# Re-timing of the attention, gMLP, output-projection and modulation steps, a fused gate norm, and a pad tile

A Trainium2 kernel in Tile, reviewed for correctness before it was run.

## The reference

~~~python
import jax, jax.numpy as jnp
from jax import lax
import numpy as np
D_MODEL = 1024
BATCH = 1
SEQ = 512
DEPTH = 1
D_MIX = D_MODEL
N_HEADS = 8
N_KV_HEADS = 2
HEAD_DIM = 64
D_ATTN = N_HEADS * HEAD_DIM
D_KV = N_KV_HEADS * HEAD_DIM
WINDOW = 128
BLOCK = 128
D_GMLP = D_MIX - D_ATTN
CHUNK = 128
N_GMLP_GROUPS = 8
GMLP_GROUP_DIM = D_GMLP // N_GMLP_GROUPS
D_IN = D_ATTN + 2 * D_KV + 2 * D_GMLP
N_EXPERTS = 16
CAPACITY_FACTOR = 2
D_FF_EXPERT = 2816
EPS = 1e-6
MASK_VALUE = -1e30
kernel_name = "hymba_ec_hybrid_encoder_block"
def rms_norm(x, g):
    xf = x.astype(jnp.float32)
    y = xf * lax.rsqrt(jnp.mean(xf * xf, axis=-1, keepdims=True) + EPS)
    return (y * g.astype(jnp.float32)).astype(x.dtype)
def layer_norm(x, g, b):
    xf = x.astype(jnp.float32)
    mu = jnp.mean(xf, axis=-1, keepdims=True)
    xc = xf - mu
    y = xc * lax.rsqrt(jnp.mean(xc * xc, axis=-1, keepdims=True) + EPS)
    return (y * g.astype(jnp.float32) + b.astype(jnp.float32)).astype(x.dtype)
def modulate(h, shift, scale):
    return h * (1 + scale[:, None, :]) + shift[:, None, :]
def alibi_slopes(n):
    return jnp.exp2(-8.0 * jnp.arange(1, n + 1, dtype=jnp.float32) / n)
def windowed_gqa(q, k, v, sink):
    b, s = q.shape[:2]
    nb = s // BLOCK
    g = N_HEADS // N_KV_HEADS
    qb = q.reshape(b, nb, BLOCK, N_KV_HEADS, g, HEAD_DIM)
    def band(t):
        tp = jnp.pad(t, ((0, 0), (BLOCK, BLOCK), (0, 0), (0, 0)))
        tp = tp.reshape(b, nb + 2, BLOCK, N_KV_HEADS, HEAD_DIM)
        return jnp.concatenate([tp[:, :-2], tp[:, 1:-1], tp[:, 2:]], axis=2)
    kb, vb = band(k), band(v)
    scores = jnp.einsum('bnqkgd,bnskd->bnkgqs', qb, kb).astype(jnp.float32) * (HEAD_DIM ** -0.5)
    blk = jnp.arange(nb)[:, None] * BLOCK
    q_pos = blk + jnp.arange(BLOCK)[None, :]
    k_pos = blk - BLOCK + jnp.arange(3 * BLOCK)[None, :]
    dist = jnp.abs(q_pos[:, :, None] - k_pos[:, None, :])
    valid = (dist <= WINDOW) & (k_pos[:, None, :] >= 0) & (k_pos[:, None, :] < s)
    slopes = alibi_slopes(N_HEADS).reshape(N_KV_HEADS, g)
    scores = scores - slopes[:, :, None, None] * dist[None, :, None, None].astype(jnp.float32)
    scores = jnp.where(valid[None, :, None, None], scores, MASK_VALUE)
    sink_l = sink.astype(jnp.float32).reshape(N_KV_HEADS, g)[:, :, None]
    m = jnp.maximum(scores.max(axis=-1), sink_l)
    p = jnp.exp(scores - m[..., None])
    denom = p.sum(axis=-1) + jnp.exp(sink_l - m)
    probs = (p / denom[..., None]).astype(v.dtype)
    out = jnp.einsum('bnkgqs,bnskd->bnqkgd', probs, vb)
    return out.reshape(b, s, D_ATTN)
def spatial_gating(u, v, ln_g, ln_b, w_s, b_s):
    b, s = v.shape[:2]
    nb = s // CHUNK
    vn = layer_norm(v, ln_g, ln_b).reshape(b, nb, CHUNK, N_GMLP_GROUPS, GMLP_GROUP_DIM)
    z = jnp.einsum('gts,bnsgc->bntgc', w_s, vn) + b_s.T[:, :, None]
    return u * z.reshape(b, s, D_GMLP)
def expert_choice_ffn(h, w_router, w_gate, w_up, w_down):
    b, s, d = h.shape
    cap = CAPACITY_FACTOR * s // N_EXPERTS
    aff = jax.nn.softmax((h @ w_router).astype(jnp.float32), axis=-1)
    gates, idx = lax.top_k(jnp.swapaxes(aff, 1, 2), cap)
    xs = jax.vmap(lambda hb, ib: hb[ib])(h, idx)
    hid = jax.nn.silu(jnp.einsum('becd,edf->becf', xs, w_gate)) * jnp.einsum('becd,edf->becf', xs, w_up)
    out = jnp.einsum('becf,efd->becd', hid, w_down) * gates[..., None].astype(h.dtype)
    return jax.vmap(lambda ob, ib: jnp.zeros((s, d), h.dtype).at[ib.reshape(-1)].add(ob.reshape(-1, d)))(out, idx)
def setup_inputs(seed: int = 0) -> dict:
    key = jax.random.key(seed)
    ks = jax.random.split(key, 24)
    nrm = jax.random.normal
    L, D = DEPTH, D_MODEL
    return {
        "x": nrm(ks[0], (BATCH, SEQ, D), jnp.float32),
        "c": nrm(ks[1], (BATCH, D), jnp.float32),
        "w_ada": nrm(ks[2], (L, D, 6 * D), jnp.float32) * (0.5 * D ** -0.5),
        "b_ada": 0.01 * nrm(ks[3], (L, 6 * D), jnp.float32),
        "norm_pre_mix": 1.0 + 0.1 * nrm(ks[4], (L, D), jnp.float32),
        "norm_post_mix": 1.0 + 0.1 * nrm(ks[5], (L, D), jnp.float32),
        "w_in": nrm(ks[6], (L, D, D_IN), jnp.float32) * D ** -0.5,
        "sink": 0.5 * nrm(ks[7], (L, N_HEADS), jnp.float32),
        "sgu_ln_g": 1.0 + 0.1 * nrm(ks[8], (L, D_GMLP), jnp.float32),
        "sgu_ln_b": 0.01 * nrm(ks[9], (L, D_GMLP), jnp.float32),
        "w_s": nrm(ks[10], (L, N_GMLP_GROUPS, CHUNK, CHUNK), jnp.float32) * CHUNK ** -0.5,
        "b_s": 1.0 + 0.1 * nrm(ks[11], (L, N_GMLP_GROUPS, CHUNK), jnp.float32),
        "norm_out_attn": 1.0 + 0.1 * nrm(ks[12], (L, D_ATTN), jnp.float32),
        "norm_out_gmlp": 1.0 + 0.1 * nrm(ks[13], (L, D_GMLP), jnp.float32),
        "w_out": nrm(ks[14], (L, D_MIX, D), jnp.float32) * D_MIX ** -0.5,
        "norm_pre_ffn": 1.0 + 0.1 * nrm(ks[15], (L, D), jnp.float32),
        "norm_post_ffn": 1.0 + 0.1 * nrm(ks[16], (L, D), jnp.float32),
        "w_router": nrm(ks[17], (L, D, N_EXPERTS), jnp.float32) * D ** -0.5,
        "w_gate": nrm(ks[18], (L, N_EXPERTS, D, D_FF_EXPERT), jnp.float32) * D ** -0.5,
        "w_up": nrm(ks[19], (L, N_EXPERTS, D, D_FF_EXPERT), jnp.float32) * D ** -0.5,
        "w_down": nrm(ks[20], (L, N_EXPERTS, D_FF_EXPERT, D), jnp.float32) * D_FF_EXPERT ** -0.5,
    }
def reference(x, c, w_ada, b_ada, norm_pre_mix, norm_post_mix, w_in, sink, sgu_ln_g, sgu_ln_b,
              w_s, b_s, norm_out_attn, norm_out_gmlp, w_out, norm_pre_ffn, norm_post_ffn,
              w_router, w_gate, w_up, w_down):
    b, s, _ = x.shape
    for l in range(DEPTH):
        mod = jax.nn.silu(c) @ w_ada[l] + b_ada[l]
        shift1, scale1, gate1, shift2, scale2, gate2 = jnp.split(mod, 6, axis=-1)
        h = modulate(rms_norm(x, norm_pre_mix[l]), shift1, scale1)
        proj = h @ w_in[l]
        q, k, v, zg = jnp.split(proj, [D_ATTN, D_ATTN + D_KV, D_ATTN + 2 * D_KV], axis=-1)
        attn = windowed_gqa(q.reshape(b, s, N_HEADS, HEAD_DIM),
                            k.reshape(b, s, N_KV_HEADS, HEAD_DIM),
                            v.reshape(b, s, N_KV_HEADS, HEAD_DIM), sink[l])
        u, vg = jnp.split(jax.nn.gelu(zg), 2, axis=-1)
        gm = spatial_gating(u, vg, sgu_ln_g[l], sgu_ln_b[l], w_s[l], b_s[l])
        mix = jnp.concatenate([rms_norm(attn, norm_out_attn[l]), rms_norm(gm, norm_out_gmlp[l])], axis=-1)
        x = x + gate1[:, None, :] * rms_norm(mix @ w_out[l], norm_post_mix[l])
        h2 = modulate(rms_norm(x, norm_pre_ffn[l]), shift2, scale2)
        y = expert_choice_ffn(h2, w_router[l], w_gate[l], w_up[l], w_down[l])
        x = x + gate2[:, None, :] * rms_norm(y, norm_post_ffn[l])
    return x
_drawn_inputs = setup_inputs
def setup_inputs(seed=0):
    import zlib
    import numpy as np
    out = dict(_drawn_inputs(seed))
    spreads = {}
    factors = {'sink': 6.305, 'sgu_ln_b': 17.039}
    for name, (base, spread) in spreads.items():
        noise = np.random.default_rng([zlib.crc32(name.encode()), seed]).standard_normal(out[name].shape)
        drawn = base * np.exp(spread * noise) if base else spread * noise
        out[name] = __import__('jax').numpy.asarray(drawn.astype(out[name].dtype))
    for name, factor in factors.items():
        out[name] = (out[name] * factor).astype(out[name].dtype)
    return out
~~~

## The kernel before

This version passed the check below.

Parts that the change does not touch are left out, as marked.

~~~python
from contextlib import ExitStack
import concourse.bass as bass
import concourse.tile as tile
from concourse import mybir
from concourse._compat import with_exitstack
F32 = mybir.dt.float32
F32R = mybir.dt.float32r
BF16 = mybir.dt.bfloat16
I32 = mybir.dt.int32
AF = mybir.ActivationFunctionType
OP = mybir.AluOpType
P = 128
S, D = 512, 1024
NB = S // P
KD = D // P
NH, NKV, HD = 8, 2, 64
DA = NH * HD
DKV = NKV * HD
DG = D - DA
NG = 8
DIN = DA + 2 * DKV + 2 * DG
NE = 16
FF = 2816
FH = FF // 2
CAP = 2 * S // NE
EPS = 1e-6
N1, N2, N3, N4 = 6, 3, 3, 1
_SET = dict(dynamic_dma_scratch_size=1024)
NJ = FH // P
LAG = 2
LAST = ((0, 512, (0, 2, 4, 6, 8, 10, 11)), (512, 256, (0, 4, 8, 11)), (768, 256, (0, 4, 8, 11)))
WPL = {0: 1, 1: 5, 2: 3, 3: 0}
ORDER = (0,) * N1 + (1,) * N2 + (2,) * N3 + (3,) * N4
XK = len(ORDER) - KD
SEQ = "d0 m1 q0 d1 m2 d2 m3 q1 d3 m4 q2 d4 m5 q3 d5 m6 q4 d6 m7 a0 q5 d7 a1 q6 a2 q7 a3"
M3 = (8, 8, 9, 9, 11)
GS, RS = 20, 21
HIP = (1, 3, 5, 7)
ZC = (5, 6, 10, 12)
XC = (10, 13, 18, 21)
OWS = (5, 6, 4, 4)
TINY = 2.0 ** -126
ALPHA = (2 / 3) ** 0.2
GUESS = 520466879.0
@with_exitstack
def encoder_block(ctx, tc, x, c, w_ada, b_ada, norm_pre_mix, norm_post_mix, w_in, sink, sgu_ln_g,
                  sgu_ln_b, w_s, b_s, norm_out_attn, norm_out_gmlp, w_out, norm_pre_ffn,
                  norm_post_ffn, w_router, w_gate, w_up, w_down, out):
    nc = tc.nc
    cp = ctx.enter_context(tc.tile_pool(name="cp", bufs=1))
    rs = ctx.enter_context(tc.tile_pool(name="rs", bufs=2))
    sl = ctx.enter_context(tc.tile_pool(name="sl", bufs=N1))
    ps = ctx.enter_context(tc.tile_pool(name="ps", bufs=8, space=bass.MemoryType.PSUM))
    def phase(name, side, bufs=1):
        st = ExitStack()
        return st, st.enter_context(tc.tile_pool(name=name, bufs=bufs, side=side, reuse_waits="tile"))
    closeE, ea = phase("early", "left")
    closeA, at = phase("att", "right")
    def slot(shape, name="s"):
        return sl.tile([P] + shape, F32, name=name, tag="slot")
    def place(i, shape, dt, name):
        return cp.tile([P] + shape, dt, name=name, tag=f"place{i}")
    def bank(name="b"):
        return ps.tile([P, 512], F32, name=name, tag="bank")
    def rows_of(ap):
        return ap.rearrange("(k p) f -> p k f", p=P)
    def by_row(v):
        return v.rearrange("(k p) -> k p", p=P)
    prm = ea.tile([P, 2, P], F32, name="prm")
    col, prows = {}, {}
    def params(i, lst):
        row = 0
        for nm, ap, n in lst:
            nc.sync.dma_start(prm[row:row + n, i], ap)
            col[nm] = (i, row)
            row += n
        prows[i] = row
        return row
    np0 = params(0, (("c", by_row(c[0]), 8), ("ba", by_row(b_ada[0]), 48), ("npm", by_row(norm_pre_mix[0]), 8)))
    x_sb = cp.tile([P, NB, D], F32, name="x_sb")
    for b in range(NB):
        nc.sync.dma_start(x_sb[:, b, :], x[0, b * P:(b + 1) * P, :])
    ada = w_ada[0].rearrange("(k p) (m f) -> p k m f", p=P, m=6)
    wq = []
    for k in range(KD):
        t = slot([FF], name="wq")
        a = t[:, :2048].rearrange("p (s k w) -> p s k w", k=KD, s=2)
        for m in range(2):
            nc.sync.dma_start(a[:, m], ada[:, :, m, k * P:(k + 1) * P])
        nc.sync.dma_start(t[:, 2048:], w_in[0, k * P:(k + 1) * P, 0:768])
        wq.append((a, t[:, 2048:]))
    w_gu = {}
    def load_gu(s, i):
        lo = 1280 if s == "g" else 768
        t = slot([4, 512], name="wi") if i else place("gu".index(s), [4, 512], F32, "wi")
        nc.sync.dma_start(t, rows_of(w_in[0, i * 512:(i + 1) * 512, lo:lo + 512]))
        w_gu[s, i] = t
    def more_loads():
        nonlocal wsT, lng, lnb, wst, nsink, wr
        n1 = params(1, (("npf", by_row(norm_pre_ffn[0]), 8), ("pom", by_row(norm_post_mix[0]), 8),
                         ("pof", by_row(norm_post_ffn[0]), 8), ("nog", by_row(norm_out_gmlp[0]), 4), ("bs", b_s[0], 8)))
        col["noa"] = (1, n1)
        for g in range(2):
            nc.sync.dma_start(prm[n1:n1 + 4, 1, g * HD:(g + 1) * HD],
                              norm_out_attn[0, g * 256:(g + 1) * 256].rearrange("(j d) -> j d", d=HD))
        prows[1] = n1 + 4
        nsink = at.tile([P, NH], F32, name="nsink")
        nc.sync.dma_start(nsink, sink.to_broadcast([P, NH]))
        wr = cp.tile([P, KD, NE], F32, name="wr")
        nc.sync.dma_start(wr, w_router[0].rearrange("(k p) e -> p k e", p=P))
        sgu = ea.tile([P, 2 * D], F32, name="sgu")
        wsT, lng, lnb = sgu[:, :D].rearrange("p (g t) -> p g t", g=NG), sgu[:, D:D + DG], sgu[:, D + DG:]
        nc.sync.dma_start(lng, sgu_ln_g.to_broadcast([P, DG]))
        nc.sync.dma_start(lnb, sgu_ln_b.to_broadcast([P, DG]))
    def load_wst():
        nonlocal wst
        wst = slot([NG, P], name="wst")
        nc.sync.dma_start(wst, w_s[0].rearrange("g t s -> t g s"))
    wsT = lng = lnb = wst = nsink = wr = None
    ident = cp.tile([P, P], F32, name="ident")
    nc.gpsimd.memset(ident, 0.0)
    nc.gpsimd.affine_select(out=ident, in_=ident, compare_op=OP.not_equal, fill=1.0, base=0,
                            pattern=[[-1, P]], channel_multiplier=1)
    ones = cp.tile([P, 1], F32, name="ones")
    nc.gpsimd.memset(ones, 1.0)
    iota64 = cp.tile([P, CAP], F32, name="iota64")
    nc.gpsimd.iota(iota64, pattern=[[1, CAP]], base=0, channel_multiplier=0,
                   allow_small_or_imprecise_dtypes=True)
    before = cp.tile([P, 3 * P + S], BF16, name="before")
    nc.gpsimd.memset(before, 0.0)
    nc.gpsimd.affine_select(out=before, in_=before, compare_op=OP.is_ge, fill=-TINY, base=-3 * P,
                            pattern=[[1, 3 * P + S]], channel_multiplier=-1)
    dist = at.tile([P, 3 * P], BF16, name="dist")
    qs = cp.tile([P, 4], F32, name="qs")
    for h in range(NH):
        nc.gpsimd.memset(qs[h // 4 * 64:h // 4 * 64 + 64, h % 4:h % 4 + 1], -HD ** -0.5 * 2.0 ** (h + 1))
    wsp = cp.tile([P, KD, 32], F32, name="wsp")
    nc.gpsimd.memset(wsp, 0.0)
    fold = cp.tile([P, NE], F32, name="fold")
    def t2k(shape, dt=F32, name="t2"):
        return ea.tile([P] + shape, dt, name=name, tag="t2", bufs=3)
    def make_dist():
        d, neg = t2k([3 * P]), t2k([3 * P])
        nc.gpsimd.iota(d, pattern=[[1, 3 * P]], base=-P, channel_multiplier=-1,
                       allow_small_or_imprecise_dtypes=True)
        nc.gpsimd.tensor_scalar(neg, d, -1.0, 0.0, op0=OP.mult, op1=OP.add)
        nc.vector.tensor_tensor(dist, d, neg, op=OP.max)
        nc.gpsimd.affine_select(out=dist, in_=dist, compare_op=OP.is_ge, fill=256e30, base=0,
                                pattern=[[1, 3 * P]], channel_multiplier=-1)
        nc.gpsimd.affine_select(out=dist, in_=dist, compare_op=OP.is_ge, fill=256e30, base=2 * P,
                                pattern=[[-1, 3 * P]], channel_multiplier=1)
    def rsqrt(dst, h, n):
        i = rs.tile([P, n], I32, name="rs_i", tag=f"rs_i{min(n, 2)}", bufs=2 if n == 1 else 1)
        nc.vector.tensor_scalar(i, h.bitcast(I32), -0.5, GUESS, op0=OP.mult, op1=OP.add)
        y = i.bitcast(F32)
        t = rs.tile([P, n], F32, name="rs_t", tag=f"rs_t{min(n, 2)}", bufs=2 if n == 1 else 1)
        def square():
            if n == 1:
                nc.vector.scalar_tensor_tensor(t, y, h, y, op0=OP.mult, op1=OP.mult)
            else:
                nc.vector.tensor_tensor(t, y, y, op=OP.mult)
                nc.vector.tensor_tensor(t, t, h, op=OP.mult)
        square()
        p = rs.tile([P, n], F32, name="rs_p", tag=f"rs_y{min(n, 2)}")
        nc.vector.scalar_tensor_tensor(p, t, 5 / 3 / ALPHA ** 2, t, op0=OP.add, op1=OP.mult)
        z = rs.tile([P, n], F32, name="rs_y", tag=f"rs_y{min(n, 2)}")
# ... lines 167 to 172 left out
    pc = [cp.tile([P, 64], F32, name=f"pc{i}") for i in range(2)]
# ... lines 174 to 181 left out
    cs = cp.tile([P, 8], F32, name="cs")
# ... lines 183 to 188 left out
    junk = ea.tile([P, D], BF16, name="junk")
    ssx = cp.tile([P, NB], F32, name="ssx")
    rx = cp.tile([P, NB], F32, name="rx")
    xT = [place(i, [4, S], F32, "xT") for i in range(2)]
    rxb = ea.tile([P, S], F32, name="rxb")
    def x_cols(b):
        for i in range(2):
# ... lines 196 to 200 left out
            if b < NB - 1:
                nc.vector.tensor_copy(o, v)
            else:
                nc.scalar.activation(o, v, AF.Copy)
    def x_rsqrt(b0, b1):
# ... lines 206 to 213 left out
    s1 = cp.tile([P, 8], F32, name="s1")
    sh1 = cp.tile([P, 8], F32, name="sh1")
    hhp = [place(i, [2, S], F32R, "hh") for i in "az"] + [place(3, [4, S], F32R, "hh")]
    hlp = [place(4 + i, [4, S], F32R, "hl") for i in range(2)]
    hh = [hhp[k // 2][:, k % 2] if k < 4 else hhp[2][:, k - 4] for k in range(KD)]
    hl = [hlp[k // 4][:, k % 4] for k in range(KD)]
    def mod_rows(pm, col, w, n, first, last):
        for j in range(4):
# ... lines 222 to 228 left out
    def mod1_rows(k):
        pm = bank("pm")
        for kk in range(0, KD, 2):
            for j in range(4):
                nc.tensor.matmul(pm[32 * j:32 * j + 32, :P], cs[:, kk + j % 2:kk + j % 2 + 1].to_broadcast([P, 32]),
                                 wq[k][0][:, j // 2, kk + j % 2], start=(kk == 0), stop=(kk == KD - 2),
                                 tile_position=(0, 32 * j))
        rows = rs.tile([P, P], F32, name="rows", bufs=1)
        nc.vector.tensor_copy(rows, pm[:, :P])
        m = mod_cols(rows, P)[:, 0]
        ms = rs.tile([P, 2], F32, name="ms")
# ... lines 240 to 244 left out
    def modulate(k):
        hf = t2k([S])
        nc.vector.scalar_tensor_tensor(hf, xT[k // 4][:, k % 4], s1[:, k:k + 1], rxb, op0=OP.mult, op1=OP.mult)
        nc.scalar.activation(hh[k], hf, AF.Identity, bias=sh1[:, k:k + 1])
        nc.vector.scalar_tensor_tensor(hl[k], hf, sh1[:, k:k + 1], hh[k].bitcast(F32), op0=OP.add, op1=OP.subtract)
    def wparts():
        return (ea.tile([P, 640], F32R, name="wh", bufs=3), ea.tile([P, 640], F32R, name="wl", bufs=3))
    def split(hi, lo, src):
        nc.scalar.activation(hi, src, AF.Copy)
        nc.gpsimd.tensor_tensor(lo, src, hi.bitcast(F32), op=OP.subtract)
    def mm3(o, ah, al, bh, bl, start, stop):
        nc.tensor.matmul(o, ah, bh, start=start, stop=False)
# ... lines 257 to 259 left out
    def qkv(k):
# ... lines 261 to 267 left out
        for m in range(6):
            h, l, c0 = (wh, wl, m * P) if m < 4 else (vh, vl, (m - 4) * P)
            mm3(qkp[m], h[:, c0:c0 + P], l[:, c0:c0 + P], hh[k], hl[k], k == 0, k == KD - 1)
    G0 = cp.tile([P, D], F32, name="G0")
    mods = cp.tile([P, 4, 8], F32, name="mods")
    g1c, sh2, s2, g2c = (mods[:, i] for i in range(4))
    rb = cp.tile([P, NE], F32, name="rb")
    acc = {}
    def mod2(i, kk):
        t = slot([2, D], name="ada2")
        nc.sync.dma_start(t, ada[:, 2 * kk:2 * kk + 2, 2 + i])
        if kk == 0:
            acc[i] = (ea if i < 2 else at).tile([P, D], F32, name="racc")
        for r in range(2):
            k = 2 * kk + r
            if k == 0:
                nc.vector.tensor_scalar(acc[i], t[:, r], cs[:, k:k + 1], None, op0=OP.mult)
            else:
                nc.vector.scalar_tensor_tensor(acc[i], t[:, r], cs[:, k:k + 1], acc[i], op0=OP.mult, op1=OP.add)
    def mod2_cols(i):
        pm = bank("pm2")
        mod_rows(pm, ones, acc[i].rearrange("p (j w) -> p j w", j=4), 256, True, True)
        rows = at.tile([P, 256], F32, name="rows2", tag="pT", bufs=2)
# ... lines 291 to 297 left out
        elif i == 2:
            nc.vector.tensor_tensor(s2, s2, pcol("npf", 0, 8), op=OP.mult)
            pb = bank("pb")
            for k in range(KD):
                mod_rows(pb, sh2[:, k:k + 1], wr[:, k:k + 1].to_broadcast([P, 4, NE]), NE, k == 0, k == KD - 1)
            nc.vector.tensor_scalar(rb, pb[:, :NE], -1.0, None, op0=OP.mult)
            nc.vector.scalar_tensor_tensor(wsp[:, :, :NE], wr, -1.0, s2.unsqueeze(2).to_broadcast([P, KD, NE]),
                                           op0=OP.mult, op1=OP.mult)
        elif i == 3:
# ... lines 307 to 320 left out
    def emit(what, k):
# ... lines 322 to 325 left out
        elif what == "q":
            if k == KD - 1:
                for i in range(2):
                    p = bank()
# ... lines 330 to 339 left out
            elif k == 6:
                load_gu("g", 1)
        else:
            mod2(0, k)
    emit("m", 0)
# ... lines 345 to 353 left out
    qk = at.tile([P, 5, S], F32, name="qk")
# ... lines 355 to 358 left out
    v_sb = at.tile([P, NB, DKV], F32, name="v_sb")
    vT = t2k([S])
    nc.vector.tensor_copy(vT, qkp[5])
    vn = place(0, [NB, DG], F32, "vn")
    us = []
    probs, po = {}, {}
    def attn_scores(n, j):
# ... lines 366 to 368 left out
        pr = at.tile([P, 2, 3 * P + 1], F32, name="pr", bufs=LAG + 2)
        nc.gpsimd.tensor_copy(pr[:, :, w], nsink.rearrange("p (g j) -> p j g", j=4)[:, j])
        m = rs.tile([P, 2], F32, name="am", bufs=3)
        dn = rs.tile([P, 2], F32, name="dn", bufs=3)
# ... lines 373 to 383 left out
        for g in range(2):
            nc.gpsimd.tensor_scalar(pr[:, g, :w], pr[:, g, :w], dn[:, g:g + 1], 0.0, op0=OP.mult, op1=OP.add)
        probs[n, j] = pr
    pTs = {}
    def attn_out(n, j):
        k0, k1 = max(0, n - 1), min(NB, n + 2)
        nk = k1 - k0
        if j == 0 or (n, j) == (NB - 1, 2):
            po[n, j] = bank("po")
        else:
            po[n, j] = po[n, j - 1]
        for g in range(2):
            if j % 2 == 0:
                pTs[g] = at.tile([P, 3, 2, P], F32, name="pT", tag="pT", bufs=2)
            pt = bank("ptr")
            for i in range(nk):
                nc.tensor.transpose(pt[:, i * P:(i + 1) * P], probs[n, j][:, g, i * P:(i + 1) * P], ident)
            o, v = pTs[g][:, :nk, j % 2], pt[:, :nk * P].rearrange("p (i q) -> p i q", i=nk)
            if g:
                nc.vector.tensor_copy(o, v)
            else:
                nc.scalar.activation(o, v, AF.Copy)
        if j % 2:
            for i in range(nk):
                for g in range(2):
                    nc.tensor.matmul(po[n, j][g * HD:(g + 1) * HD, (j - 1) * P:(j + 1) * P],
                                     v_sb[:, k0 + i, g * HD:(g + 1) * HD], pTs[g][:, i].rearrange("p j q -> p (j q)"),
                                     start=(i == 0), stop=(i == nk - 1))
    mix = {}
    def mix_parts(b, i):
        if (b, i) not in mix:
            mix[b, i] = place("az"[i], [2, 4 * P], F32R, "mix")
        return mix[b, i][:, 0], mix[b, i][:, 1]
    sqs, pva = {}, {}
    rav = cp.tile([P, 3, NB], F32, name="rav")
    ra, rz, vg = (rav[:, i] for i in range(3))
    def attn_end(n, j0, j1):
        mh, ml = mix_parts(n, 0)
        c, p = slice(j0 * P, j1 * P), po[n, j0]
        nc.scalar.activation(mh[:, c], p[:, c], AF.Copy)
        nc.vector.tensor_tensor(ml[:, c], p[:, c], mh[:, c].bitcast(F32), op=OP.subtract)
        if j0 == 0:
            sqs[n] = at.tile([P, S], F32, name="sq") if n < NB - 1 else place("z", [S], F32, "sq")
        nc.scalar.activation(sqs[n][:, c], p[:, c], AF.Square)
    def attn_var(n):
        sq = sqs[n]
        p = bank("pva")
        for j in range(4):
            nc.tensor.matmul(p[:, 0:1], sq[:, j * P:(j + 1) * P], ones, start=(j == 0), stop=(j == 3))
        v = rs.tile([P, 1], F32, name="vv")
        nc.vector.tensor_scalar(v, p[:, 0:1], -0.5 / DA, -0.5 * EPS, op0=OP.mult, op1=OP.add)
        rsqrt(ra[:, n:n + 1], v, 1)
    def gate_norm():
        mv = rs.tile([P, NB, 2], F32, name="mv", bufs=1)
        for b in range(NB):
            st = rs.tile([P, 6], F32, name="st")
            nc.vector.bn_stats(st, vn[:, b])
            nc.vector.bn_aggr(mv[:, b], st)
        h = rs.tile([P, NB], F32, name="hv", bufs=1)
        nc.vector.tensor_scalar(h, mv[:, :, 1], EPS, -0.5, op0=OP.add, op1=OP.mult)
        r = rs.tile([P, NB], F32, name="rln", bufs=1)
        rsqrt(r, h, NB)
        for b in range(NB):
            v = vn[:, b]
            nc.vector.tensor_scalar(v, v, mv[:, b, 0:1], r[:, b:b + 1], op0=OP.subtract, op1=OP.mult)
            nc.gpsimd.tensor_tensor(v, v, lng, op=OP.mult)
            nc.gpsimd.tensor_tensor(v, v, lnb, op=OP.add)
    def spatial():
        for g in range(0, NG, 2):
            pz = bank("pz")
            for r in range(2):
                nc.tensor.matmul(pz[:, r * 256:(r + 1) * 256], wsT[:, g + r], vn[:, :, (g + r) * 64:(g + r + 1) * 64],
                                 start=True, stop=True)
            for r in range(2):
                u = us[0][:, :, (g + r) * 64:(g + r + 1) * 64]
                nc.vector.scalar_tensor_tensor(u, pz[:, r * 256:(r + 1) * 256].rearrange("p (b c) -> p b c", b=NB),
                                               pcol("bs", g + r), u, op0=OP.add, op1=OP.mult)
    def gmlp_var():
        for b in range(NB):
            sumsq(vg[:, b:b + 1], us[0][:, b], ow.tile([P, S], BF16, name="jk"))
        nc.vector.tensor_scalar(vg, vg, -0.5 / DG, -0.5 * EPS, op0=OP.mult, op1=OP.add)
        rsqrt(rz, vg, NB)
    def gmlp_cols(b):
        z = us[0][:, b]
        p = bank("mx")
        for k in range(4):
            nc.tensor.transpose(p[:, k * P:(k + 1) * P], z[:, k * P:(k + 1) * P], ident)
        mh, ml = mix_parts(b, 1)
        nc.scalar.activation(mh, p, AF.Copy)
        nc.vector.tensor_tensor(ml, p, mh.bitcast(F32), op=OP.subtract)
    pacc = {}
    def unit(s, k):
        if k == 0:
            pacc[s] = [bank("p" + s) for _ in range(NB)]
        wh, wl = (w[:, :512] for w in wparts())
        split(wh, wl, w_gu[s, k // 4][:, k % 4])
        for b in range(NB):
            t = slice(b * P, (b + 1) * P)
            mm3(pacc[s][b], hh[k][:, t], hl[k][:, t], wh, wl, k == 0, k == KD - 1)
    def v_rows():
        pv = bank("pv")
        for b in range(NB):
            nc.tensor.transpose(pv[:, b * P:(b + 1) * P], vT[:, b * P:(b + 1) * P], ident)
        nc.vector.tensor_copy(v_sb.rearrange("p b d -> p (b d)"), pv)
    def gelu(s, dst):
        for b in range(NB):
            nc.scalar.activation(dst[:, b], pacc[s][b], AF.Gelu_apprx_tanh)
    for k in range(KD):
        unit("g", k)
        if k == 0:
            v_rows()
        mod2(1 + k // 4, k % 4)
        if k == 2:
            mod2_cols(0)
        if k in (0, 3):
            load_gu("u", k // 3)
    gelu("g", vn)
    for k in range(4):
        unit("u", k)
        if k in (0, 3):
            mod2_cols(1 + k // 3)
        if k == 0:
            gate_norm()
    wo = {}
    def out_weights(kk):
        t = slot([2, D], name="wo")
        if kk < 2:
            for g in range(2):
                r0 = g * 256 + kk * P
                nc.sync.dma_start(t[g * HD:(g + 1) * HD], w_out[0, r0:r0 + P, :].rearrange("(j d) f -> d j f", d=HD))
        else:
            nc.sync.dma_start(t, rows_of(w_out[0, kk * 256:(kk + 1) * 256, :]))
        for r in range(2):
            k = kk * 2 + r
            g = pcol("noa", k) if k < 4 else pcol("nog", k - 4)
            if k in WPL:
                w = place(WPL[k], [2, D], F32R, "wo")
                pieces = [(w[:, 0], w[:, 1], slice(0, D))]
                wo[k] = [(w[:, 0, c], w[:, 1, c]) for c in (slice(0, S), slice(S, D))]
            elif k < KD - 1:
                w = wz[k - 4]
                pieces = [(w[:, :D], w[:, D:2 * D], slice(0, D))]
                wo[k] = [(w[:, c:c + S], w[:, D + c:D + c + S]) for c in (0, S)]
            else:
                w = [t[:, 2 * D:2 * D + S] for t in wz] + [ow.tile([P, S], F32R, name="wz7")]
                wo[k] = [(w[0], w[1]), (w[2], w[3])]
                pieces = [(w[0], w[1], slice(0, S)), (w[2], w[3], slice(S, D))]
            for hi, lo, c in pieces:
                if k in HIP:
                    nc.gpsimd.tensor_scalar(hi, t[:, r, c], g, 0.0, op0=OP.mult, op1=OP.add)
                else:
                    nc.scalar.activation(hi, t[:, r, c], AF.Copy, scale=g)
                nc.vector.scalar_tensor_tensor(lo, t[:, r, c], g, hi.bitcast(F32), op0=OP.mult, op1=OP.subtract)
    aff = cp.tile([P, NB, NE], F32, name="aff")
    afs = cp.tile([P, NB, NE], F32, name="afs")
    r2 = cp.tile([P, NB], F32, name="r2")
    pyb, ty, ssy = {}, {}, {}
    def project(b, hf, k0, k1):
        i = k0 // 4
        if k0 % 4 == 0:
            pyb[b, i, hf] = bank("py")
        p = pyb[b, i, hf]
        mh, ml = mix_parts(b, i)
        for k in range(k0, k1):
            wh, wl = wo[k][hf]
            t = slice(k % 4 * P, (k % 4 + 1) * P)
            mm3(p, mh[:, t], ml[:, t], wh, wl, k % 4 == 0, k % 4 == 3)
    def project_z(b, hf):
        project(b, hf, 4, KD)
        ty[b, hf] = ow.tile([P, S], F32, name="ty", bufs=2) if hf else us[0][:, b]
        nc.scalar.activation(ty[b, hf], pyb[b, 1, hf], AF.Copy, scale=rz[:, b:b + 1])
    def residual(b, hf):
        if hf == 0:
            ssy[b] = rs.tile([P, 2], F32, name="ss")
        ss, t = ssy[b], ty[b, hf]
        nc.vector.scalar_tensor_tensor(t, pyb[b, 0, hf], ra[:, b:b + 1], t, op0=OP.mult, op1=OP.add)
        sumsq(ss[:, hf:hf + 1], t, ow.tile([P, S], BF16, name="jk"))
        nc.vector.tensor_tensor(t, t, G0[:, hf * 512:(hf + 1) * 512], op=OP.mult)
        if hf == 0:
            nc.vector.tensor_scalar(ss[:, 0:1], ss[:, 0:1], -0.5 / D, -0.5 * EPS, op0=OP.mult, op1=OP.add)
            return
        v = rs.tile([P, 1], F32, name="vv")
        nc.vector.scalar_tensor_tensor(v, ss[:, 1:2], -0.5 / D, ss[:, 0:1], op0=OP.mult, op1=OP.add)
        r = rs.tile([P, 1], F32, name="rr", bufs=4)
        rsqrt(r, v, 1)
        for h in range(2):
            xb = x_sb[:, b, h * 512:(h + 1) * 512]
            nc.vector.scalar_tensor_tensor(xb, ty[b, h], r, xb, op0=OP.mult, op1=OP.add)
    hTs, lts = {}, {}
    def x2_cols(b):
        xb = x_sb[:, b]
        jk = ow.tile([P, S], BF16, name="jk")
        hTs[b] = hT = ow.tile([P, KD, P], F32, name="hT")
        ss = rs.tile([P, 2], F32, name="ss", tag="ss2")
        for i in range(2):
            sumsq(ss[:, i:i + 1], xb[:, i * S:(i + 1) * S], jk)
        for i in range(2):
            p = bank("ph")
            for k in range(4):
                nc.tensor.transpose(p[:, k * P:(k + 1) * P], xb[:, (i * 4 + k) * P:(i * 4 + k + 1) * P], ident)
            pv = p.rearrange("p (k t) -> p k t", k=4)
            if i:
                nc.vector.tensor_copy(hT[:, 4:8], pv)
            else:
                nc.scalar.activation(hT[:, 0:4], pv, AF.Copy)
        nc.vector.tensor_scalar(ss[:, 0:1], ss[:, 0:1], -0.5 / D, -0.5 * EPS, op0=OP.mult, op1=OP.add)
        v = rs.tile([P, 1], F32, name="vv")
        nc.vector.scalar_tensor_tensor(v, ss[:, 1:2], -0.5 / D, ss[:, 0:1], op0=OP.mult, op1=OP.add)
        rsqrt(r2[:, b:b + 1], v, 1)
    def logits(b):
        hT = hTs[b]
        pl = bank("pl")
        for r in range(2):
            for j in range(4):
                nc.tensor.matmul(pl[32 * j:32 * j + 32, :P], wsp[:, 4 * r + j], hT[:, 4 * r + j], start=(r == 0),
                                 stop=(r == 1), tile_position=(0, 32 * j))
        lts[b] = rs.tile([P, P], F32, name="rows", bufs=1)
        nc.vector.tensor_copy(lts[b], pl[:, :P])
    def affinity(b):
        pl2 = bank("pl2")
        nc.tensor.matmul(pl2[:, :NE], lts[b], fold, start=True, stop=True)
        lg = rs.tile([P, NE], F32, name="lg")
        nc.vector.scalar_tensor_tensor(lg, pl2[:, :NE], r2[:, b:b + 1], rb, op0=OP.mult, op1=OP.add)
        mx = rs.tile([P, 1], F32, name="mx")
        nc.vector.tensor_reduce(mx, lg, axis=mybir.AxisListType.X, op=OP.min)
        sm = rs.tile([P, 1], F32, name="sm")
        nc.scalar.activation(lg, lg, AF.Exp, bias=mx, scale=-1.0, accum_out=sm)
        nc.vector.reciprocal(sm, sm)
        nc.vector.tensor_scalar(afs[:, b], lg, sm, 2.0 ** 24, op0=OP.mult, op1=OP.mult)
        nc.vector.tensor_scalar(aff[:, b], lg, sm, None, op0=OP.mult)
    us.append(place(4, [NB, DG], F32, "us"))
    todo, ow, closeO, s2p, wz = {}, None, None, None, []
    def at_step(i, *fs):
        todo.setdefault(i, []).extend(fs)
    def swap():
        nonlocal ow, closeO, s2p
        closeE.close()
        s2p = ctx.enter_context(tc.tile_pool(name="s2p", bufs=N2, side="left", reuse_waits="tile"))
        closeO, ow = phase("outw", "left")
        wz.extend(s2p.tile([P, FF], F32R, name="wz", tag="slot") for _ in range(3))
    for k in range(4):
        at_step(k, (unit, "u", k + 4))
    at_step(4, (gelu, "u", us[0]), (spatial,), (swap,))
    for k in range(4):
        at_step(OWS[k], (out_weights, k))
        at_step(M3[k], (mod2, 3, k))
    at_step(M3[4], (mod2_cols, 3))
    at_step(5, (gmlp_var,))
    for n in range(NB):
        z0, s0 = ZC[n], 4 * n + LAG + 3
        at_step(z0, (gmlp_cols, n))
        at_step(z0 + 1, (project_z, n, 0))
        at_step(z0 + 2, (project_z, n, 1))
        if n < NB - 1:
            at_step(s0, (attn_end, n, 0, 4))
            at_step(s0 + 1, (attn_var, n), (project, n, 0, 0, 4))
            at_step(s0 + 2, (project, n, 1, 0, 4), (residual, n, 0))
            at_step(s0 + 3, (residual, n, 1))
        else:
            at_step(s0 - 1, (attn_end, n, 0, 2))
            at_step(s0, (attn_end, n, 2, 4), (project, n, 0, 0, 2), (attn_var, n), (project, n, 1, 0, 2))
            at_step(s0 + 1, (project, n, 0, 2, 4), (project, n, 1, 2, 4))
            at_step(s0 + 2, (residual, n, 0))
            at_step(s0 + 3, (residual, n, 1))
        x0 = XC[n]
        at_step(x0, (x2_cols, n))
        at_step(x0 + 1 if n else 13, (logits, n))
        at_step(x0 + 2 if n else 14, (affinity, n))
    def gate2():
        nonlocal t3, G1
        t3 = place(3, [2048], F32, "ex")
        G1 = t3[:, D:]
        spread(G1, g2c)
    def rank_part():
        p, r = bank("rt"), rs.tile([P, NB], F32, name="part", bufs=1)
        for b in range(NB - 1):
            nc.tensor.transpose(p[:, b * P:(b + 1) * P], afs[:, b, 0:1].to_broadcast([P, P]), ident)
        for b in range(NB - 1):
            o = (NB - 1 - b) * P
            nc.vector.scalar_tensor_tensor(ty[NB - 1, b % 2][:, :3 * P], p[:, :3 * P], afs[:, b, 0:1], before[:, o:o + 3 * P],
                                           op0=OP.subtract, op1=OP.is_gt, accum_out=r[:, b:b + 1])
        part.extend((p, r))
    t3 = G1 = None
    part = []
    at_step(RS, (rank_part,))
    at_step(GS, (gate2,))
    for i in range(4 * NB + LAG + 8):
        if i < 16:
            attn_scores(i // 4, i % 4)
        if LAG <= i < LAG + 16:
            attn_out((i - LAG) // 4, (i - LAG) % 4)
        for f, *a in todo.get(i, ()):
            f(*a)
        if i == LAG + 15:
            closeA.close()
    closeO.close()
    s4p = ctx.enter_context(tc.tile_pool(name="s4p", bufs=N4, side="left", reuse_waits="tile"))
    s3p = ctx.enter_context(tc.tile_pool(name="s3p", bufs=N3, side="right", reuse_waits="tile"))
    nch = [0]
    def chunk(ap, shape=(FF,)):
        i = nch[0] % len(ORDER)
        nch[0] += 1
        t = (sl, s2p, s3p, s4p)[ORDER[i]].tile([P] + list(shape), F32, name="w", tag="slot")
        for o, i in zip([t[:, h] for h in range(len(ap))], ap) if isinstance(ap, list) else [(t, ap)]:
            nc.sync.dma_start(o, i)
        return t
    t0 = place(4, [2048], F32, "ex")
    t2, t4 = (place(i, [2 * S], F32, "ex") for i in "az")
    hid, scr = t0[:, :FH], t0[:, 1536:2048]
    xsb = [t2[:, i * S:(i + 1) * S] for i in range(2)]
    otb = [t4[:, i * S:(i + 1) * S] for i in range(2)]
    oh, ohr = (t3[:, i * 256:(i + 1) * 256].rearrange("p (b c) -> p b c", b=NB) for i in range(2))
    oh2 = t3[:, S:2 * S].rearrange("p (b a c) -> p b a c", b=NB, a=2)
    XS, GC, OT, Y, rk = {}, {}, {}, [], {}
    def ranks(e, p, dst, rows, c0, c1, junk):
        for b in rows:
            o = (NB - 1 - b) * P
            nc.vector.scalar_tensor_tensor(junk[:, :c1 - c0], p[:, c0:c1], afs[:, b, e:e + 1],
                                           before[:, o + c0:o + c1], op0=OP.subtract, op1=OP.is_gt,
                                           accum_out=dst[:, b:b + 1])
            yield b
    def aff_rows(e, p, blocks):
        for b in blocks:
            nc.tensor.transpose(p[:, b * P:(b + 1) * P], afs[:, b, e:e + 1].to_broadcast([P, P]), ident)
    def route(e):
        rk[e] = rank = rs.tile([P, NB], F32, name="rank")
# ... lines 710 to 712 left out
        if e == 0:
# ... lines 714 to 718 left out
            for b in ranks(e, part[0], part[1], (NB - 1,), 0, 3 * P, scr):
                nc.vector.tensor_tensor(rank[:, b:b + 1], rank[:, b:b + 1], part[1][:, b:b + 1], op=OP.add)
                pick(b)
        else:
            aff_rows(e, p, range(NB))
            for b in ranks(e, p, rank, range(NB), 0, S, scr):
                pick(b)
        XS[e] = xs = xsb[e % 2].rearrange("p (k c) -> p k c", k=KD)
        px = [bank("px") for _ in range(2)]
        for i in range(2):
# ... lines 729 to 744 left out
    def route_back(e):
        nc.vector.tensor_tensor(oh, iota64.unsqueeze(1).to_broadcast([P, NB, CAP]),
                                rk[e].unsqueeze(2).to_broadcast([P, NB, CAP]), op=OP.is_equal)
        nc.gpsimd.tensor_copy(oh2, oh.unsqueeze(2).to_broadcast([P, NB, 2, CAP]))
        pgc = bank("pgc")
        for b in range(NB):
            nc.tensor.matmul(pgc[:, 0:1], oh2[:, b].rearrange("p a c -> p (a c)"), aff[:, b, e:e + 1],
                             start=(b == 0), stop=(b == NB - 1))
        gc = rs.tile([P, 1], F32, name="gc")
# ... lines 754 to 761 left out
    NW = [512, 512, FH - 1024]
    CUT = FH + 512
    KORD = (0, 4, 1, 5, 2, 6, 3, 7)
    def in_places(ap):
        a, b, c = place(0, [2048], F32, "w"), place(1, [2, FF - CUT], F32, "w"), place(5, [2048], F32, "w")
        for i, t in enumerate((a, c)):
            nc.sync.dma_start(t[:, :CUT], ap[i][:, :CUT])
            nc.sync.dma_start(b[:, i], ap[i][:, CUT:])
        return [(a, b[:, 0]), (c, b[:, 1])]
    def up_proj(e, w, extra=KD):
        pb = [bank("pf") for _ in range(3)]
        ts = {}
        for i, k in enumerate(KORD):
            rows = [w[0, e, kk * P:(kk + 1) * P, :] for kk in KORD[i:i + 2]]
            if i == extra:
# ... lines 777 to 780 left out
            for n in range(3):
                for h in range(2):
                    o = h * FH + n * 512
                    t = ts[k][0][:, o:o + NW[n]] if o < CUT else ts[k][1][:, o - CUT:o - CUT + NW[n]]
                    nc.tensor.matmul(pb[n][h * 64:(h + 1) * 64, :NW[n]], XS[e][:, k], t,
                                     start=(i == 0), stop=(i == KD - 1))
        return pb
    hT = oe = None
    def hidden(e, between):
# ... lines 790 to 793 left out
        between()
        pu = up_proj(e, w_up, XK if e == 0 else KD)
        if e == 0:
            t1 = place(5, [2048], F32, "ex")
# ... lines 798 to 810 left out
    def expert(e, between):
# ... lines 812 to 829 left out
        for b in range(NB):
            for dh in range(2):
# ... lines 832 to 835 left out
                if e == 0:
                    nc.vector.tensor_copy(yb, p)
                else:
                    nc.vector.tensor_tensor(yb, p, yb, op=OP.add)
    def last_expert(e):
        hidden(e, lambda: route_back(e))
        ssf = rs.tile([P, 3, NB], F32, name="ssf")
        wd = w_down[0, e].rearrange("(h p j) d -> p h j d", h=2, j=NJ)
        def finish(i, c0, w, oe):
            ds = slice(c0, c0 + w)
            for b in range(NB):
# ... lines 847 to 850 left out
                sumsq(ssf[:, i, b:b + 1], yb, scr[:, :w])
                nc.gpsimd.tensor_tensor(yb, yb, G1[:, ds], op=OP.mult)
        last = None
        for i, (c0, w, cuts) in enumerate(LAST):
            pd = bank("pd")
            for j0, j1 in zip(cuts, cuts[1:]):
# ... lines 857 to 861 left out
                if last:
                    finish(*last)
                    last = None
            o = oe[:, :w] if i % 2 else hid[:, :w]
            nc.vector.tensor_scalar(o, pd[:, :w], GC[e], None, op0=OP.mult)
            last = i, c0, w, o
        finish(*last)
        v = rs.tile([P, NB], F32, name="vf")
# ... lines 870 to 872 left out
        r = rs.tile([P, NB], F32, name="rf")
        rsqrt(r, v, NB)
        for b in range(NB):
            for c0, c1 in ((0, 256), (256, D)) if b == 0 else ((0, D),):
                f = Y[b // 2][:, b % 2, c0:c1]
                nc.vector.scalar_tensor_tensor(f, f, r[:, b:b + 1], x_sb[:, b, c0:c1], op0=OP.mult, op1=OP.add)
# ... lines 879 to 883 left out
_INS = ['x', 'c', 'w_ada', 'b_ada', 'norm_pre_mix', 'norm_post_mix', 'w_in', 'sink', 'sgu_ln_g', 'sgu_ln_b',
        'w_s', 'b_s', 'norm_out_attn', 'norm_out_gmlp', 'w_out', 'norm_pre_ffn', 'norm_post_ffn', 'w_router',
        'w_gate', 'w_up', 'w_down']
_OUTS = [((1, 512, 1024), 'float32')]
def kernel(**inputs):
# ... lines 889 to 895 left out
    for name in _INS:
        a = _np.ascontiguousarray(inputs[name])
        arrays[f"in_{name}_dram"] = a
        args.append(nc.dram_tensor(f"in_{name}_dram", a.shape, _mybir.dt.from_np(a.dtype), kind="ExternalInput").ap())
    for i, (shape, dtype) in enumerate(_OUTS):
        dt = _mybir.dt.from_np(_np.dtype(dtype))
        args.append(nc.dram_tensor(f"out_{i}_dram", shape, dt, kind="ExternalOutput").ap())
# ... lines 903 to 908 left out
~~~

## The change

The change re-spreads the mixer phase over the attention steps. Only two of the eight "u" units run before the step loop and the other six run inside it. Gelu, spatial gating, output weights, the fourth modulation vector, projections, residuals and router logits move to later steps through the tables `U0`, `GV`, `AE`, `YC`, `ZC`, `XC`, `OWS` and `M3`. The gate layer norm becomes two fused Vector passes instead of one Vector and two GpSimd passes, and a small pad tile shifts the SBUF layout.

~~~diff
--- before.py
+++ after.py
@@ -32,15 +32,20 @@
 WPL = {0: 1, 1: 5, 2: 3, 3: 0}
 ORDER = (0,) * N1 + (1,) * N2 + (2,) * N3 + (3,) * N4
 XK = len(ORDER) - KD
 SEQ = "d0 m1 q0 d1 m2 d2 m3 q1 d3 m4 q2 d4 m5 q3 d5 m6 q4 d6 m7 a0 q5 d7 a1 q6 a2 q7 a3"
-M3 = (8, 8, 9, 9, 11)
+U0 = 2
 GS, RS = 20, 21
+M3 = (10, 11, 12, 13, 14)
+GV = 7
+AE = (5, 11, 13)
+YC = (10, 12, 14, 17)
 HIP = (1, 3, 5, 7)
-ZC = (5, 6, 10, 12)
-XC = (10, 13, 18, 21)
-OWS = (5, 6, 4, 4)
+ZC = (7, 9, 11, 13)
+XC = (13, 15, 18, 21)
+OWS = (8, 9, 6, 7)
 TINY = 2.0 ** -126
+PAD = 32
 ALPHA = (2 / 3) ** 0.2
 GUESS = 520466879.0
 @with_exitstack
 def encoder_block(ctx, tc, x, c, w_ada, b_ada, norm_pre_mix, norm_post_mix, w_in, sink, sgu_ln_g,
@@ -48,8 +53,9 @@
                   norm_post_ffn, w_router, w_gate, w_up, w_down, out):
     nc = tc.nc
     cp = ctx.enter_context(tc.tile_pool(name="cp", bufs=1))
     rs = ctx.enter_context(tc.tile_pool(name="rs", bufs=2))
+    cp.tile([P, PAD], F32, name="pad")
     sl = ctx.enter_context(tc.tile_pool(name="sl", bufs=N1))
     ps = ctx.enter_context(tc.tile_pool(name="ps", bufs=8, space=bass.MemoryType.PSUM))
     def phase(name, side, bufs=1):
         st = ExitStack()
@@ -438,17 +444,16 @@
         for b in range(NB):
             st = rs.tile([P, 6], F32, name="st")
             nc.vector.bn_stats(st, vn[:, b])
             nc.vector.bn_aggr(mv[:, b], st)
+            nc.vector.scalar_tensor_tensor(vn[:, b], vn[:, b], mv[:, b, 0:1], lng, op0=OP.subtract, op1=OP.mult)
         h = rs.tile([P, NB], F32, name="hv", bufs=1)
         nc.vector.tensor_scalar(h, mv[:, :, 1], EPS, -0.5, op0=OP.add, op1=OP.mult)
         r = rs.tile([P, NB], F32, name="rln", bufs=1)
         rsqrt(r, h, NB)
         for b in range(NB):
             v = vn[:, b]
-            nc.vector.tensor_scalar(v, v, mv[:, b, 0:1], r[:, b:b + 1], op0=OP.subtract, op1=OP.mult)
-            nc.gpsimd.tensor_tensor(v, v, lng, op=OP.mult)
-            nc.gpsimd.tensor_tensor(v, v, lnb, op=OP.add)
+            nc.vector.scalar_tensor_tensor(v, v, r[:, b:b + 1], lnb, op0=OP.mult, op1=OP.add)
     def spatial():
         for g in range(0, NG, 2):
             pz = bank("pz")
             for r in range(2):
@@ -497,13 +502,12 @@
             mod2_cols(0)
         if k in (0, 3):
             load_gu("u", k // 3)
     gelu("g", vn)
-    for k in range(4):
+    for k in range(U0):
         unit("u", k)
-        if k in (0, 3):
-            mod2_cols(1 + k // 3)
         if k == 0:
+            mod2_cols(1)
             gate_norm()
     wo = {}
     def out_weights(kk):
         t = slot([2, D], name="wo")
@@ -620,36 +624,34 @@
         closeE.close()
         s2p = ctx.enter_context(tc.tile_pool(name="s2p", bufs=N2, side="left", reuse_waits="tile"))
         closeO, ow = phase("outw", "left")
         wz.extend(s2p.tile([P, FF], F32R, name="wz", tag="slot") for _ in range(3))
-    for k in range(4):
-        at_step(k, (unit, "u", k + 4))
-    at_step(4, (gelu, "u", us[0]), (spatial,), (swap,))
+    for k in range(U0, KD):
+        at_step(k - U0, (unit, "u", k))
+    at_step(1, (mod2_cols, 2))
+    at_step(KD - U0, (gelu, "u", us[0]), (spatial,), (swap,))
+    at_step(GV, (gmlp_var,))
     for k in range(4):
         at_step(OWS[k], (out_weights, k))
         at_step(M3[k], (mod2, 3, k))
     at_step(M3[4], (mod2_cols, 3))
-    at_step(5, (gmlp_var,))
     for n in range(NB):
-        z0, s0 = ZC[n], 4 * n + LAG + 3
-        at_step(z0, (gmlp_cols, n))
-        at_step(z0 + 1, (project_z, n, 0))
-        at_step(z0 + 2, (project_z, n, 1))
+        for i, f in enumerate(((gmlp_cols, n), (project_z, n, 0), (project_z, n, 1))):
+            at_step(ZC[n] + i, f)
+        y0 = YC[n]
         if n < NB - 1:
-            at_step(s0, (attn_end, n, 0, 4))
-            at_step(s0 + 1, (attn_var, n), (project, n, 0, 0, 4))
-            at_step(s0 + 2, (project, n, 1, 0, 4), (residual, n, 0))
-            at_step(s0 + 3, (residual, n, 1))
+            at_step(y0, (attn_var, n), (project, n, 0, 0, 4))
+            at_step(y0 + 1, (project, n, 1, 0, 4), (residual, n, 0))
+            at_step(y0 + 2, (residual, n, 1))
+            at_step(AE[n], (attn_end, n, 0, 4))
         else:
-            at_step(s0 - 1, (attn_end, n, 0, 2))
-            at_step(s0, (attn_end, n, 2, 4), (project, n, 0, 0, 2), (attn_var, n), (project, n, 1, 0, 2))
-            at_step(s0 + 1, (project, n, 0, 2, 4), (project, n, 1, 2, 4))
-            at_step(s0 + 2, (residual, n, 0))
-            at_step(s0 + 3, (residual, n, 1))
-        x0 = XC[n]
-        at_step(x0, (x2_cols, n))
-        at_step(x0 + 1 if n else 13, (logits, n))
-        at_step(x0 + 2 if n else 14, (affinity, n))
+            at_step(y0 - 1, (attn_end, n, 0, 2))
+            at_step(y0, (attn_end, n, 2, 4), (project, n, 0, 0, 2), (attn_var, n), (project, n, 1, 0, 2))
+            at_step(y0 + 1, (project, n, 0, 2, 4), (project, n, 1, 2, 4))
+            at_step(y0 + 2, (residual, n, 0))
+            at_step(y0 + 3, (residual, n, 1))
+        for i, f in enumerate(((x2_cols, n), (logits, n), (affinity, n))):
+            at_step(XC[n] + i, f)
     def gate2():
         nonlocal t3, G1
         t3 = place(3, [2048], F32, "ex")
         G1 = t3[:, D:]
~~~

## The check

The check is the build for the chip, then a run in the instruction-level simulator with its race detector on. The run must end, and the outputs must be finite and agree with the reference within bounds. The ways it can end:

A. it passes
B. a data race: two accesses to the same memory (SBUF, PSUM or DRAM) that nothing orders, a PSUM bank conflict among them
C. a semaphore race: a wait that different increments can meet, or an increment or clear that is not ordered with a wait and can change what the wait sees
D. deadlock or hang: instructions wait on each other for ever, whether the build finds the cycle, the simulator stops, or the run times out
E. NaN or inf turns up in an output or on the way
F. wrong values: finite, but they differ from the reference by more than the check allows
G. a read of memory that was never written or still holds another tile's data, or an access out of bounds
H. the build refuses the kernel: no space, an operand or instruction that the hardware rules do not allow, or a check of the builder such as low-precision accumulation
I. the chip stops the program with an error

## The review, before the run

**Safe: single-slot places, by step.**
- Place "a": unit u 1 is the last reader of `hh[0..1]`, before the loop. `attn_end` 0/1/2/3 runs at 5/11/13/16. The last `project` of the earlier block is at 11/13/15, and at 11 and 13 it is appended before the next `attn_end`.
- Place "z": `gmlp_cols` runs at 7/9/11/13, each after the previous block's `project_z(n, 1)` in list order. `sqs[3]` takes it at 16, after `project_z(3, 1)` at 15.
- Places 0, 1, 3, 5: `out_weights(0)` and `(1)` run at 8 and 9. Unit u 7 ends at 5 and `spatial` at 6.
- Place 4: `us` is written by `gelu` at 6; its last `hl` reader, unit u 3, runs at 1.

**Safe: other buffers.**
- `sq` (one buffer) is written 5/11/13 and read by `attn_var` at 10/12/14.
- `ty` (two buffers) is taken at 9/11/13/15 and released at 12/14/16.
- `hT` and `lts` do not overlap with `XC` = 13/15/18/21.
- `acc[2]` is read at step 1, long before `acc[3]` is written at 10.
- `closeE` at 6 follows the last `wparts`, `lng` and `wsT` uses. In `todo[6]` `swap` precedes `out_weights(2)`, so `wz` exists.

**Safe: order and numerics.**
- `gmlp_var` at 7 precedes `project_z(0, 0)`, which overwrites `us[0][:, 0]` at 8.
- `gate_norm` computes ((v − mean)·g)·r + b, the same function as before.

**PSUM count.** `pacc["u"]` holds four banks until step 6. Adding one `po` and the transients stays within eight. Later steps hold at most two `po` and two `py` plus transients.

**SBUF space.** The pad adds 128 bytes per partition. With `s2p`, `ow` and `at` all open, a rough count of the visible tiles leaves only a few hundred bytes. This is tight but probably fits.

**Least trusted: `mod2_cols(3)` at its new step.** It takes `rows = at.tile([P, 256], F32, name="rows2", tag="pT", bufs=2)`, sharing two slots with `pTs[g] = at.tile([P, 3, 2, P], F32, name="pT", tag="pT", bufs=2)`. `attn_out` takes both slots at even j and frees them only after the matmuls at the next odd j.

With the old `M3[4]` = 11, step 11 runs `attn_out` number 9, block 2 with j = 1. Both pT tiles were finished in code order, so `rows2` had a slot.

Now `M3[4]` = 14. Step 14 first runs `attn_out` number 12, block 3 with j = 0, which fills both slots. `mod2_cols(3)` follows in the same step, so `rows2` is a third live tile for two slots. Its first write must wait for the odd-j matmuls of `attn_out(3, 1)` at step 15.

Reordering alone could rescue this, but the bank order closes a cycle:
1. After filling `rows`, `mod2_cols` must turn it into columns, as `mod1_rows` does with `mod_cols(rows, P)`. That body is not shown. It needs a PE result, which by the Trainium skill's PSUM page can land only in PSUM, and every PSUM tile here carries tag "bank".
2. That bank's first write reads `rows`, so it waits for the pT slot.
3. The score banks and `pt = bank("ptr")` of step 15 come later in code order under the same tag. They cannot be first written before it.
4. The pT slots are freed only by matmuls that read the second half of `pTs[g]`, copied from those `ptr` banks.

So `rows2` waits for pT, pT waits for `ptr`, `ptr` waits for the `mod_cols` bank, and that bank waits for `rows2`. Free banks do not help, because the blockage is first-write order. The scheduler should find this cycle at build time. An odd-j step (13 or 15) would avoid it, with `mod2(3, 3)` still ahead of it.

`mod2_cols(2)` at step 1 is harmless, since no `attn_out` has run yet.

Chances: A 0.15, B 0.02, C 0.01, D 0.72, E 0.01, F 0.02, G 0.02, H 0.04, I 0.01.

Forecast: D

## The result

The version deadlocked.

~~~text
DeadlockException: Deadlock detected!
Tile w_2545 (needed by I-2546, InstDMACopy from kernel.py::690) is waiting for a slot of tag 'slot' of pool 's2p' (bufs=3); all of that tag's slots are held by wz_1398, wz_1399, wz_1400.
Tile w_2670 (needed by I-2673, InstDMACopy from kernel.py::770) is waiting for a slot of tag 'place0' of pool 'cp' (bufs=1); all of that tag's slots are held by wo_1563.
Tile w_2671 (needed by I-2674, InstDMACopy from kernel.py::771) is waiting for a slot of tag 'place1' of pool 'cp' (bufs=1); all of that tag's slots are held by wo_1506.
Tile w_2672 (needed by I-2675, InstDMACopy from kernel.py::770) is waiting for a slot of tag 'place5' of pool 'cp' (bufs=1); all of that tag's slots are held by wo_1509.
Tile w_2689 (needed by I-2690, InstDMACopy from kernel.py::690) is waiting for a slot of tag 'slot' of pool 'sl' (bufs=6); all of that tag's slots are held by w_2497, w_2505, w_2513, w_2521, w_2529, w_2537.
Tile rows2_1985 (needed by I-1986, InstTensorCopy from kernel.py::297) is waiting for a slot of tag 'pT' of pool 'att' (bufs=2); all of that tag's slots are held by pT_1970, pT_1975.
If the tiles on a line above must be live at the same time, raise bufs= for their tag or give some of them another tag.
  line 905, in kernel: with _tile.TileContext(nc) as tc:
~~~

## The repair

A later version passed the same check. Against the failing version:

~~~diff
--- before.py
+++ after.py
@@ -29,38 +29,36 @@
 NJ = FH // P
 LAG = 2
 LAST = ((0, 512, (0, 2, 4, 6, 8, 10, 11)), (512, 256, (0, 4, 8, 11)), (768, 256, (0, 4, 8, 11)))
 WPL = {0: 1, 1: 5, 2: 3, 3: 0}
 ORDER = (0,) * N1 + (1,) * N2 + (2,) * N3 + (3,) * N4
 XK = len(ORDER) - KD
 SEQ = "d0 m1 q0 d1 m2 d2 m3 q1 d3 m4 q2 d4 m5 q3 d5 m6 q4 d6 m7 a0 q5 d7 a1 q6 a2 q7 a3"
 U0 = 2
 GS, RS = 20, 21
-M3 = (10, 11, 12, 13, 14)
+M3 = (10, 11, 12, 13, 15)
 GV = 7
 AE = (5, 11, 13)
 YC = (10, 12, 14, 17)
 HIP = (1, 3, 5, 7)
 ZC = (7, 9, 11, 13)
 XC = (13, 15, 18, 21)
 OWS = (8, 9, 6, 7)
 TINY = 2.0 ** -126
-PAD = 32
 ALPHA = (2 / 3) ** 0.2
 GUESS = 520466879.0
 @with_exitstack
 def encoder_block(ctx, tc, x, c, w_ada, b_ada, norm_pre_mix, norm_post_mix, w_in, sink, sgu_ln_g,
                   sgu_ln_b, w_s, b_s, norm_out_attn, norm_out_gmlp, w_out, norm_pre_ffn,
                   norm_post_ffn, w_router, w_gate, w_up, w_down, out):
     nc = tc.nc
     cp = ctx.enter_context(tc.tile_pool(name="cp", bufs=1))
     rs = ctx.enter_context(tc.tile_pool(name="rs", bufs=2))
-    cp.tile([P, PAD], F32, name="pad")
     sl = ctx.enter_context(tc.tile_pool(name="sl", bufs=N1))
     ps = ctx.enter_context(tc.tile_pool(name="ps", bufs=8, space=bass.MemoryType.PSUM))
     def phase(name, side, bufs=1):
         st = ExitStack()
         return st, st.enter_context(tc.tile_pool(name=name, bufs=bufs, side=side, reuse_waits="tile"))
     closeE, ea = phase("early", "left")
     closeA, at = phase("att", "right")
     def slot(shape, name="s"):
         return sl.tile([P] + shape, F32, name=name, tag="slot")
@@ -121,19 +119,19 @@
     def load_wst():
         nonlocal wst
         wst = slot([NG, P], name="wst")
         nc.sync.dma_start(wst, w_s[0].rearrange("g t s -> t g s"))
     wsT = lng = lnb = wst = nsink = wr = None
     ident = cp.tile([P, P], F32, name="ident")
     nc.gpsimd.memset(ident, 0.0)
     nc.gpsimd.affine_select(out=ident, in_=ident, compare_op=OP.not_equal, fill=1.0, base=0,
                             pattern=[[-1, P]], channel_multiplier=1)
-    ones = cp.tile([P, 1], F32, name="ones")
+    ones = cp.tile([P, 40], F32, name="ones")[:, 0:1]
     nc.gpsimd.memset(ones, 1.0)
     iota64 = cp.tile([P, CAP], F32, name="iota64")
     nc.gpsimd.iota(iota64, pattern=[[1, CAP]], base=0, channel_multiplier=0,
                    allow_small_or_imprecise_dtypes=True)
     before = cp.tile([P, 3 * P + S], BF16, name="before")
     nc.gpsimd.memset(before, 0.0)
     nc.gpsimd.affine_select(out=before, in_=before, compare_op=OP.is_ge, fill=-TINY, base=-3 * P,
                             pattern=[[1, 3 * P + S]], channel_multiplier=-1)
     dist = at.tile([P, 3 * P], BF16, name="dist")
~~~

## Which parts matter

Each of these was run through the same check:

- only the part of the repair at lines 38 to 38 (from `M3 = (10, 11, 12, 13, 14)`) of the failing version: passed the check
- only the part of the repair at lines 57 to 57 (from `cp.tile([P, PAD], F32, name="pad")`) of the failing version: deadlocked, as before
- only the part of the repair at lines 130 to 130 (from `ones = cp.tile([P, 1], F32, name="ones")`) of the failing version: was refused by the build ("ValueError: Not enough space for pool "outw" with 11 kb per partition, max_allocated=0 in MemoryType.SB. There was 10.9375 kb per partition left /   Pool allocated at kernel.py:62 /   line 906, in kernel: encoder_block(tc, *args)")

## Why

The fault is the new step number for `mod2_cols(3)`: `M3 = (10, 11, 12, 13, 14)` read by `at_step(M3[4], (mod2_cols, 3))`.

`mod2_cols` takes `rows = at.tile([P, 256], F32, name="rows2", tag="pT", bufs=2)`. `attn_out` uses the same two slots. At even j it takes one `pT` per group. It fills the first half then and the second half at the next odd j, and reads both in the matmuls under `if j % 2:`.

In code order around step 14, with `LAG` = 2:
1. Step 14 runs `attn_scores(3, 2)`, then `attn_out` number 12, block 3, j = 0. Both slots are now held.
2. `mod2_cols(3)` follows, first in `todo[14]`. Its `rows2` is a third tile for two slots.
3. Step 15 runs `attn_out(3, 1)`, which fills the second halves and holds the last reads of both `pT` tiles.

So the waiter comes after its holders, but the holders' last use comes after the waiter. This matches the tool: `rows2_1985` waits on tag `pT`, held by `pT_1970, pT_1975`. `mod2_cols(3)` is the only `mod2_cols` call made after any `pT` exists, so that tile is its `rows2`.

That alone need not deadlock, since ready work may be reordered. The closing link is most likely the PSUM tag. The only new tiles in `attn_out(3, 1)` are `pt = bank("ptr")`, and banks are first written in code order. If `mod2_cols` passes `rows` through a bank, as `mod1_rows` seems to with `mod_cols(rows, P)`, that bank waits for `rows2`. The `ptr` banks behind it then wait too, so the `pT` slots are never freed. No `bank` line appears in the message. That fits a block by order rather than by lack of slots, but it does not prove one. The body of `mod_cols` and the end of `mod2_cols` are left out.

The other tool lines are consistent with downstream waits. The `wz` and `wo` tiles are read by `project`, whose remaining calls and banks come later in code order. The `w` chunks feed experts that come later still.

With the old value 11, `mod2_cols(3)` ran after `attn_out` number 9, block 2, j = 1, when every use of the two `pT` tiles was already behind it.

The repair that counts is `M3 = (10, 11, 12, 13, 15)`. Alone, with the pad kept, it passed. Step 15 runs `attn_out(3, 1)` before its `todo` list, so the last reads of both slots precede `rows2` in code order. This is a cure: the three-tiles-for-two-slots overlap is gone.

The other two edits are not needed to cure the deadlock. Removing the pad alone still deadlocked. Widening `ones` to 40 floats alone was refused for space: `outw` wanted 11 kb and 10.9375 kb was left, a shortfall of 64 bytes. Together they move about 128 bytes per partition from the pad into `ones`. Why the layout should keep those bytes, the runs do not settle.

Raising `bufs` for `pT`, or giving `rows2` its own tag, is what the message suggests. Neither was run, and SBUF space is very short here.

## On a chip

The builder objects: it found the deadlock at build time, so there was no finished program to run on a chip. This rests on the tool message; nothing shown says what a chip would do with such a kernel.

## The review in hindsight

The review forecast D and named the place. The deciding step was turning the table entry into a loop trip: "Step 14 first runs `attn_out` number 12, block 3 with j = 0, which fills both slots." It then looked for what stops the scheduler from reordering its way out, and named the bank order. It said openly that the `mod_cols` body was not shown, so that link stayed an inference, and the runs do not print it either.

Its proposed step 15 is the one the repair uses. Step 13 was not run.

One small flaw is the space estimate. "a rough count of the visible tiles leaves only a few hundred bytes" was too generous. The refused run fell 64 bytes short after `ones` grew from 4 to 160 bytes, so the spare room was under 100 bytes. The conclusion that the version fits still held, since the `M3` change alone passed with the pad in place.

## What to carry to other kernels

When a change moves a call to another step, list every tag whose slots the call shares and count the tiles live at the new step, including those whose last read comes in a later step. A helper that borrows a slot from a loop whose tiles fill all the slots and span two trips risks a deadlock on trips where those tiles are not yet finished in code order; here an odd step passed and an even one deadlocked. Then check whether a second tag that must be first written in code order keeps the freeing work from running ahead.
